# A change to a kernel

A Trainium2 kernel in Tile. Each change is traced through the code before it is run; then its result is given, and at the end why.

## The inputs

From the reference program:

~~~python
D_MODEL = 1024
BATCH = 1
SEQ = 256
DEPTH = 2
DEC_BATCH = 8
DEC_SEQ = 4
PAST_LEN = 2048
PAGE_SIZE = 128
RET_HEADS = 4
RET_DK = D_MODEL // 8
RET_DV = D_MODEL // 4
RET_QK = RET_HEADS * RET_DK
RET_V = RET_HEADS * RET_DV
HG_HEADS = 8
HG_DK = D_MODEL // HG_HEADS
HG_DV = D_MODEL // HG_HEADS
HG_W = HG_HEADS * HG_DK
LRU_W = D_MODEL
LRU_BLOCKS = 8
LRU_BD = LRU_W // LRU_BLOCKS
CONV_W = 4
LRU_C = 8.0
N_BRANCH = 3
FFN_HIDDEN = 2816
CHUNK = 64
ROPE_BASE = 10000.0
EPS = 1e-6
IN_SPLITS = (RET_QK, RET_QK, RET_V, RET_V, HG_W, HG_W, HG_W, HG_W, LRU_W, LRU_W, N_BRANCH * D_MODEL)
IN_WIDTH = sum(IN_SPLITS)
kernel_name = "hybrid_retention_hgrn2_rglru_decode_step"
_first_inputs = setup_inputs
_narrow_inputs = setup_inputs
~~~

The reference program's inputs, by name, type and shape:

~~~text
x_prompt: float32 [1, 256, 1024]
x_sample: float32 [8, 4, 1024]
state_ret: float32 [2, 8, 4, 128, 256]
state_hgrn: float32 [2, 8, 8, 128, 128]
state_lru: float32 [2, 8, 1024]
state_conv: float32 [2, 8, 3, 1024]
ffn1_norm: float32 [2, 1024]
ffn1_w_gate: float32 [2, 1024, 2816]
ffn1_w_up: float32 [2, 1024, 2816]
ffn1_w_down: float32 [2, 2816, 1024]
mix_norm: float32 [2, 1024]
w_in: float32 [2, 1024, 12288]
merge_bias: float32 [2, 3, 1024]
w_ret_o: float32 [2, 1024, 1024]
hgrn_lb_logits: float32 [2, 1024]
hgrn_norm: float32 [2, 1024]
w_hgrn_o: float32 [2, 1024, 1024]
conv_w: float32 [2, 4, 1024]
conv_b: float32 [2, 1024]
lru_w_a: float32 [2, 8, 128, 128]
lru_b_a: float32 [2, 1024]
lru_w_x: float32 [2, 8, 128, 128]
lru_b_x: float32 [2, 1024]
lru_lambda: float32 [2, 1024]
w_lru_o: float32 [2, 1024, 1024]
w_mix_out: float32 [2, 1024, 1024]
ffn2_norm: float32 [2, 1024]
ffn2_w_gate: float32 [2, 1024, 2816]
ffn2_w_up: float32 [2, 1024, 2816]
ffn2_w_down: float32 [2, 2816, 1024]
final_norm: float32 [1024]
~~~

## The kernel

This version passes the check below.

~~~python
import math
from contextlib import ExitStack
import numpy as np
import concourse.bacc as _bacc
import concourse.bass as bass
import concourse.tile as _tile
from concourse import mybir
from concourse._compat import with_exitstack
from concourse.bass_utils import run_bass_kernel_spmd as _run
F32 = mybir.dt.float32
F32R = mybir.dt.float32r
U32 = mybir.dt.uint32
AF = mybir.ActivationFunctionType
ALU = mybir.AluOpType
PSUM = bass.MemoryType.PSUM
P = 128
DEPTH = 2
D = 1024
NC = D // P
TP = 256
NB = 8
DS = 4
TS = NB * DS
T = TP + TS
FFN = 2816
NF = FFN // P
RH = 4
HH = 8
PAST = 2048
EPS = 1e-6
LP = 3 + TP + NB * (3 + DS)
LY = LP - 3
LS = 3 + TP
WB = 13
MAXACT = 3
LOOK = 2
NRAW = 5
EVAC = 200
DOWN = ((0, 8), (8, 15), (15, 22))
LEVELS = (1, 2, 4, 8, 16, 32, 64)
C_QR, C_KR, C_VR, C_GR = 0, 4, 8, 16
C_QH, C_FH, C_IH, C_GH = 24, 32, 40, 48
C_XL, C_GL, C_GATE = 56, 64, 72
PLAN = (
    ["H0", "X0", "X1", "X2", "X3", "H1", "X4", "X5", "X6", "X7", "H2", "R0", "H3"]
    + [f"GL{n}" for n in range(NC)] + ["H4"]
    + [f"T2{n}" for n in range(NC)] + ["H5"]
    + [f"OL{n}" for n in range(NC)]
    + ["H6", "R1", "H7", "R2", "R3"]
    + [f"GH{n}" for n in range(NC)] + [f"T1{n}" for n in range(NC)] + [f"OH{n}" for n in range(NC)]
    + [f"GR{n}" for n in range(NC)] + [f"T0{n}" for n in range(NC)] + [f"OR{n}" for n in range(NC)]
    + [f"OM{n}" for n in range(NC)]
)
def units_of(item):
    kind, n = item[:-1], int(item[-1])
    if kind == "H":
        return [("in", C_FH + n), ("in", C_QH + n), ("in", C_IH + n)]
    if kind == "R":
        return [("in", C_QR + n), ("in", C_KR + n), ("in", C_VR + 2 * n), ("in", C_VR + 2 * n + 1)]
    base = {"X": C_XL, "GL": C_GL, "GH": C_GH, "GR": C_GR,
            "T0": C_GATE, "T1": C_GATE + 8, "T2": C_GATE + 16}
    if kind in base:
        return [("in", base[kind] + n)]
    return [({"OL": "lru", "OH": "hgrn", "OR": "ret", "OM": "mix"}[kind], n)]
ORDER = [u for item in PLAN for u in units_of(item)]
PARAMS = {}
NPAR = 0
for _nm, _n in (
    ("ffn1_norm", 8), ("mix_norm", 8), ("ffn2_norm", 8), ("merge_bias", 24),
    ("hgrn_lb_logits", 8), ("hgrn_norm", 8), ("conv_w", 32), ("conv_b", 8),
    ("lru_b_a", 8), ("lru_b_x", 8), ("lru_lambda", 8),
):
    for _l in range(DEPTH):
        PARAMS[_nm, _l] = NPAR
        NPAR += _n
PARAMS["final_norm"] = NPAR
NPAR += 8
@with_exitstack
def tile_hybrid(ctx: ExitStack, tc, i, o):
    nc = tc.nc
    cp = ctx.enter_context(tc.tile_pool(name="cp", bufs=1))
    wrp = ctx.enter_context(tc.tile_pool(name="wrp", bufs=5))
    wsp = ctx.enter_context(tc.tile_pool(name="wsp", bufs=3))
    slp = ctx.enter_context(tc.tile_pool(name="slp", bufs=56))
    smp = ctx.enter_context(tc.tile_pool(name="smp", bufs=2))
    pacc = ctx.enter_context(tc.tile_pool(name="pacc", bufs=3, space=PSUM))
    pmix = ctx.enter_context(tc.tile_pool(name="pmix", bufs=5, space=PSUM))
    sets = {AF.Sigmoid: 2, AF.Sqrt: 3, AF.Exp: 6, AF.Ln: 6, AF.Silu: 18, AF.Gelu_apprx_tanh: 11, AF.Tanh: 0}
    groups = {"set": None, "cur": [], "prev": []}
    def order(ins):
        for p in groups["prev"]:
            tc.add_manual_dep(ins, p.name, mybir.DependencyInfo(
                mybir.DependencyClass.NoSync, mybir.DependencyReason.DATA), reason="table order")
        groups["cur"].append(ins)
    def act(out, src, func, table=None, **kw):
        s = sets.get(func) if table is None else table
        if s is not None and s != groups["set"]:
            groups["prev"], groups["cur"], groups["set"] = groups["cur"], [], s
            if s == 6:
                ld = nc.scalar.preload_act_table_set("natural_log_exp_and_others").ins
                order(ld)
                groups["prev"], groups["cur"] = [ld], []
        r = nc.scalar.activation(out, src, func, **kw)
        if s is not None:
            order(r.ins)
        return r
    tt = nc.vector.tensor_tensor
    stt = nc.vector.scalar_tensor_tensor
    mm = nc.tensor.matmul
    uid = [0]
    def nm(s):
        uid[0] += 1
        return f"{s}_{uid[0]}"
    def chunks(dt=F32, n=NC, w=T):
        return [slp.tile([P, LP], dt, tag="chunk", name=nm("chunk"))[:, :w] for _ in range(n)]
    def small(shape, dt=F32, tag="z", bufs=2):
        return smp.tile(shape, dt, tag=tag, name=nm(tag), bufs=bufs)
    def mixps():
        return pmix.tile([P, 512], F32, tag="mix", name=nm("mix"))
    def accps():
        return pacc.tile([P, 512], F32, tag="acc", name=nm("acc"))
    x = cp.tile([P, NC, T], F32, name="x")
    par = cp.tile([P, NPAR], F32, name="par")
    nc.sync.dma_start(par, i["params"])
    for n in range(0, NC, 2):
        nc.sync.dma_start(x[:, n : n + 2, :], i["x"][:, n : n + 2, :])
    consts = {}
    def const(name, shape, dt=F32):
        t = cp.tile(list(shape), dt, name="c_" + name)
        nc.gpsimd.dma_start(t, i[name])
        consts[name] = t
        return t
    ones = cp.tile([P, P], F32, name="ones")
    nc.vector.memset(ones, 1.0)
    eps = cp.tile([P, 1], F32, name="eps")
    nc.vector.memset(eps, EPS)
    onec = cp.tile([P, 1], F32, name="onec")
    nc.vector.memset(onec, 1.0)
    dsamp = const("dsamp", (TS, RH, TS))
    lmask = const("lmask", (P, 5, 64))
    ident = const("ident", (P, P))
    qdec = const("qdec", (P, RH, TS))
    kdec = const("kdec", (P, RH, 2))
    kdecs = const("kdecs", (96, RH))
    bmask = const("bmask", (96, NB))
    fold = const("fold", (64, TS))
    qms = []
    for j in range(1):
        qm = cp.tile([P, NB * 68], F32R, name=f"qm{j}")
        nc.gpsimd.memset(qm.bitcast(F32), 0.0)
        qms.append(qm)
    qmi = [0]
    def pcol(name, l=None, n=0, w=1):
        c = PARAMS[(name, l)] if l is not None else PARAMS[name]
        return par[:, c + n : c + n + w]
    stream = []
    for l in range(DEPTH):
        for w in (1, 2):
            if w == 2:
                stream += [(i["wmx"][l, j], NC) for j in range(len(ORDER))]
            stream += [(i[f"wgu{w}"][l, m, u], NC) for m in range(NF) for u in range(2)]
            for m in range(NC):
                for k0, k1 in DOWN:
                    stream.append((i[f"wd{w}"][l, m, :, k0 * P : k1 * P], k1 - k0))
    pos = {"load": 0, "split": 0}
    raws, splits = [], []
    def split(raw, n, pool, tags, bufs):
        hi = pool.tile([P, n, P], F32R, tag=tags[0], name=nm(tags[0]), bufs=bufs)
        lo = pool.tile([P, n, P], F32R, tag=tags[1], name=nm(tags[1]), bufs=bufs)
        act(hi, raw, AF.Copy)
        tt(lo, raw, hi.bitcast(F32), ALU.subtract)
        return hi, lo
    def next_w():
        while pos["split"] < len(stream) and len(splits) <= LOOK:
            while pos["load"] < len(stream) and len(raws) < NRAW:
                src, n = stream[pos["load"]]
                pos["load"] += 1
                raw = wrp.tile([P, NC * P], F32, tag="wr", name=nm("wr"))
                nc.sync.dma_start(raw[:, : n * P], src)
                raws.append((raw, n))
            raw, n = raws.pop(0)
            pos["split"] += 1
            wh = wsp.tile([P, NC, P], F32R, tag="wh", name=nm("wh"))
            wl = wsp.tile([P, NC, P], F32R, tag="wl", name=nm("wl"))
            rv = raw[:, : n * P].rearrange("p (k c) -> p k c", k=n)
            act(wh[:, :n, :], rv, AF.Copy)
            tt(wl[:, :n, :], rv, wh[:, :n, :].bitcast(F32), ALU.subtract)
            splits.append((wh, wl))
        return splits.pop(0)
    def gemm(ps, wh, wl, n, xh, xl, k0, first, last):
        for k in range(n):
            st = first and k == 0
            sp = last and k == n - 1
            mm(ps, wh[:, k, :], xh[k0 + k], start=st, stop=False)
            mm(ps, wh[:, k, :], xl[k0 + k], start=False, stop=False)
            mm(ps, wl[:, k, :], xh[k0 + k], start=False, stop=sp)
    def evac():
        return tc.high_priority(offset=EVAC)
    def post_x(n, gname, l, nx):
        xh, xl, ss = nx
        g = pcol(gname, l, n)
        act(xh[n], x[:, n, :], AF.Copy, scale=g)
        stt(xl[n], x[:, n, :], g, xh[n].bitcast(F32), op0=ALU.mult, op1=ALU.subtract)
        sum_sq(n, ss)
    def sum_sq(n, ss):
        if n == 0:
            act(ss, x[:, n, :], AF.Square)
        else:
            sq = small([P, T], tag="w", bufs=WB)
            act(sq, x[:, n, :], AF.Square)
            tt(ss, ss, sq, ALU.add)
    def new_norm():
        return chunks(F32R), chunks(F32R), small([P, T], tag="ss", bufs=2)
    def rstd_from(ps, scale, tag="w"):
        r = small([P, T], tag=tag, bufs=WB if tag == "w" else 2)
        act(r, ps, AF.Sqrt, bias=eps, scale=scale)
        nc.vector.reciprocal(r, r)
        return r
    def norm_rstd(ss):
        ps = accps()
        mm(ps[:, :T], ones, ss, start=True, stop=True)
        return rstd_from(ps[:, :T], 1.0 / D, tag="rstd")
    par2 = cp.tile([P, 6, 16], F32, name="par2")
    lam = pcol("lru_lambda", 0, 0, 16)
    ll0 = pcol("hgrn_lb_logits", 0, 0, 8)
    ll1 = pcol("hgrn_lb_logits", 1, 0, 8)
    act(par2[:, 0, :], lam, AF.Abs)
    act(par2[:, 0, :], par2[:, 0, :], AF.Exp, scale=-1.0)
    act(par2[:, 0, :], par2[:, 0, :], AF.Ln, bias=onec)
    nc.vector.tensor_scalar(par2[:, 1, :], lam, -1.0, 0.0, ALU.mult, ALU.max)
    tt(par2[:, 0, :], par2[:, 0, :], par2[:, 1, :], ALU.add)
    nc.vector.tensor_scalar(par2[:, 1, :], par2[:, 0, :], 8.0, None, ALU.mult)
    nc.vector.tensor_scalar(par2[:, 0, :], par2[:, 0, :], -8.0, None, ALU.mult)
    negc, posc = par2[:, 0, :], par2[:, 1, :]
    e0, e1, mx = par2[:, 2, :8], par2[:, 2, 8:], par2[:, 3, :8]
    tt(mx, ll0, ll1, ALU.max)
    tt(e0, ll0, mx, ALU.subtract)
    tt(e1, ll1, mx, ALU.subtract)
    act(par2[:, 2, :], par2[:, 2, :], AF.Exp)
    tt(mx, e0, e1, ALU.add)
    nc.vector.reciprocal(mx, mx)
    tt(e0, e0, mx, ALU.mult)
    tt(e1, e1, mx, ALU.mult)
    lb, oml = par2[:, 4, :8], par2[:, 4, 8:]
    tt(lb, e0, e1, ALU.add)
    tt(lb, lb, e0, ALU.subtract)
    nc.vector.tensor_scalar(oml, lb, -1.0, 1.0, ALU.mult, ALU.add)
    def ffn(l, which, nx, next_norm):
        xh, xl, ss = nx
        rstd = norm_rstd(ss)
        hh, hl = chunks(F32R, NF), chunks(F32R, NF)
        for m in range(NF):
            pg, pu = accps(), accps()
            for u, ps in ((0, pg), (1, pu)):
                wh, wl = next_w()
                gemm(ps[:, :T], wh, wl, NC, xh, xl, 0, True, True)
            with evac():
                zg = small([P, T], tag="z", bufs=4)
                tt(zg, pg[:, :T], rstd, ALU.mult)
                act(zg, zg, AF.Silu)
                zu = small([P, T], tag="z", bufs=4)
                tt(zu, pu[:, :T], rstd, ALU.mult)
                tt(zu, zu, zg, ALU.mult)
                hi, lo = hh[m], hl[m]
                act(hi, zu, AF.Copy)
                tt(lo, zu, hi.bitcast(F32), ALU.subtract)
            pump()
        ny = next_norm()
        for m in range(NC):
            ps = accps()
            for k0, k1 in DOWN:
                wh, wl = next_w()
                for kk in range(k0, k1):
                    a, b, j = hh[kk], hl[kk], kk - k0
                    mm(ps[:, :T], wh[:, j, :], a, start=kk == 0, stop=False)
                    mm(ps[:, :T], wh[:, j, :], b, start=False, stop=False)
                    mm(ps[:, :T], wl[:, j, :], a, start=False, stop=kk == NF - 1)
            with evac():
                stt(x[:, m, :], ps[:, :T], 0.5, x[:, m, :], op0=ALU.mult, op1=ALU.add)
                next_post(m, ny)
            pump()
        return ny
    state = {}
    active, queue, done = [], [], set()
    def start(gen, weight):
        if weight:
            queue.append([gen, weight])
        else:
            active.append([gen, 0])
    def pump():
        while queue and sum(a[1] for a in active) + queue[0][1] <= MAXACT:
            active.append(queue.pop(0))
        for a in list(active):
            try:
                next(a[0])
            except StopIteration:
                active.remove(a)
    def until(key):
        while key not in done:
            assert active or queue
            pump()
    def next_post(m, ny):
        gname, l = state["next"]
        if gname is None:
            sum_sq(m, ny[2])
        else:
            post_x(m, gname, l, ny)
    def mixer(l, nx):
        xh, xl, ss = nx
        rstd = norm_rstd(ss)
        seq = iter(ORDER)
        def unit(kind, idx, a, b):
            assert next(seq) == (kind, idx)
            wh, wl = next_w()
            ps = accps()
            gemm(ps[:, :T], wh, wl, NC, a, b, 0, True, True)
            return ps[:, :T]
        src = {"a": xh, "b": xl, "n": 0}
        na, nb = chunks(F32R), chunks(F32R)
        def renorm():
            for n in range(NC):
                w = small([P, T], tag="w", bufs=WB)
                stt(w, x[:, n, :], pcol("mix_norm", l, n), rstd, op0=ALU.mult, op1=ALU.mult)
                put_y(w, na, nb, n)
                if n % 3 == 2:
                    yield
        def unit_in(c):
            if src["n"] == 4:
                src["a"], src["b"] = na, nb
            src["n"] += 1
            return unit("in", c, src["a"], src["b"])
        def normed():
            return src["n"] > 4
        def zin(c):
            ps = unit_in(c)
            if normed():
                return ps
            with evac():
                z = small([P, T], tag="z", bufs=4)
                tt(z, ps, rstd, ALU.mult)
            return z
        def zsb(c):
            z = zin(c)
            if normed():
                t = small([P, T], tag="z", bufs=4)
                with evac():
                    act(t, z, AF.Copy)
                return t
            return z
        def put_y(y, yh, yl, n):
            act(yh[n], y, AF.Copy)
            tt(yl[n], y, yh[n].bitcast(F32), ALU.subtract)
        def seqs(a):
            return a.rearrange("p (b t) -> p b t", t=7)
        xx = chunks(F32, NC, LP)
        xcw = chunks(F32, NC, LP)
        xc = [a[:, :LY] for a in xcw]
        rr = chunks(F32, NC, LY)
        ii = chunks(F32, NC, LY)
        h0 = small([P, NC, NB], tag="h0", bufs=1)
        nc.gpsimd.dma_start(h0, i["state_lru"][l])
        cv0 = small([P, NC, NB, 3], tag="cv0", bufs=1)
        nc.gpsimd.dma_start(cv0, i["state_conv"][l])
        cr = small([P, T], tag="cr", bufs=1)
        sr = small([P, T], tag="sr", bufs=1)
        nc.gpsimd.dma_start(cr, i["cosc"])
        nc.gpsimd.dma_start(sr, i["sinc"])
        cvo = small([P, NC, 1 + NB, 3], tag="cvo", bufs=1)
        def lru_in(n):
            xn, xcn = xx[n], xc[n]
            xs = seqs(xn[:, LS:])
            lw = small([P, 2, P], tag="lw")
            nc.gpsimd.dma_start(lw, i["lru_w"][l, n])
            nc.gpsimd.memset(xn[:, 0:3], 0.0)
            nc.gpsimd.tensor_copy(xs[:, :, 0:3], cv0[:, n])
            ps = unit_in(C_XL + n)
            psv = ps[:, TP:].rearrange("p (b t) -> p b t", t=DS)
            with evac():
                if normed():
                    act(xn[:, 3:LS], ps[:, :TP], AF.Copy)
                    act(xs[:, :, 3:7], psv, AF.Copy)
                else:
                    tt(xn[:, 3:LS], ps[:, :TP], rstd[:, :TP], ALU.mult)
                    tt(xs[:, :, 3:7], psv, rstd[:, TP:].rearrange("p (b t) -> p b t", t=DS), ALU.mult)
            nc.gpsimd.tensor_copy(cvo[:, n, 0, :], xn[:, TP:LS])
            nc.gpsimd.tensor_copy(cvo[:, n, 1:, :], xs[:, :, 4:7])
            cw = PARAMS["conv_w", l]
            act(xcn, xn[:, 0:LY], AF.Identity, scale=par[:, cw + n : cw + n + 1], bias=pcol("conv_b", l, n))
            for t in range(1, 4):
                stt(xcn, xn[:, t : t + LY], par[:, cw + 8 * t + n : cw + 8 * t + n + 1], xcn,
                    op0=ALU.mult, op1=ALU.add)
            start(lru_gates(n, lw), weight=0)
            pump()
        def lru_gates(n, lw):
            yield
            for wi, dst, bias in ((0, rr, "lru_b_a"), (1, ii, "lru_b_x")):
                pl = mixps()
                mm(pl[:, :LY], lw[:, wi, :], xc[n], start=True, stop=True)
                act(dst[n], pl[:, :LY], AF.Sigmoid, bias=pcol(bias, l, n))
            tt(ii[n], ii[n], xc[n], ALU.mult)
        aa = [a[:, :LY] for a in xx]
        hs = xc
        lro = small([P, NC, 1 + NB], tag="lro", bufs=1)
        def lru_scan():
            yield
            yield
            nc.sync.dma_start(o["conv"][l], cvo)
            for n in range(NC):
                c = l * 8 + n
                act(aa[n], rr[n], AF.Exp, table=0, scale=negc[:, c : c + 1])
                act(rr[n], rr[n], AF.Tanh, scale=posc[:, c : c + 1])
            for n in range(NC):
                act(xc[n], aa[n], AF.Square)
                stt(rr[n], xc[n], 1.0, rr[n], op0=ALU.add, op1=ALU.mult)
                if n % 4 == 3:
                    yield
            yield
            for n in range(NC):
                act(rr[n], rr[n], AF.Sqrt)
            yield
            for n in range(NC):
                tt(ii[n], ii[n], rr[n], ALU.mult)
                nc.gpsimd.memset(aa[n][:, LS - 1 : LY : 7], 0.0)
                nc.gpsimd.tensor_copy(ii[n][:, LS - 1 : LY : 7], h0[:, n])
                nc.vector.tensor_tensor_scan(hs[n], aa[n], ii[n], 0.0, ALU.mult, ALU.add)
                nc.gpsimd.tensor_copy(lro[:, n, 0:1], hs[n][:, TP - 1 : TP])
                nc.gpsimd.tensor_copy(lro[:, n, 1:], hs[n][:, LS + 3 : LY : 7])
                done.add(("hs", l, n))
                if n % 2:
                    yield
            nc.sync.dma_start(o["lru"][l], lro)
        def replicate(z):
            zr = small([P, 96], tag="zrep", bufs=4)
            act(zr.rearrange("p (r t) -> p r t", r=3),
                z[:, TP:].unsqueeze(1).broadcast_to((P, 3, TS)), AF.Copy)
            return zr
        def tokens(z, zr):
            pt = mixps()
            for c in range(2):
                nc.tensor.transpose(pt[:, c * P : (c + 1) * P], z[:, c * P : (c + 1) * P], ident)
            nc.tensor.transpose(pt[:96, 2 * P : 3 * P], zr, ident)
            return pt
        def stack_v(z, zr, vT, vs, v1):
            pt = tokens(z, zr)
            act(vT, pt[:, : 2 * P].rearrange("p (c d) -> p c d", c=2), AF.Copy)
            act(vs, pt[:TS, 2 * P : 3 * P], AF.Copy)
            act(v1, pt[:96, 2 * P : 3 * P], AF.Copy)
            tt(v1[32:64], pt[32:64, 2 * P : 3 * P], v1[32:64].bitcast(F32), ALU.subtract)
        def sample_q(qs):
            qm = qms[0]
            qd = qm.rearrange("p (b c) -> p b c", c=68)
            q3 = qs.rearrange("p (b t) -> p b t", t=DS)
            act(qd[:, :, 0:DS], q3, AF.Copy)
            tt(qd[:, :, TS : TS + DS], q3, qd[:, :, 0:DS].bitcast(F32), ALU.subtract)
        def split_s(st):
            return [split(st[:, 4 * g : 4 * g + 4, :], 4, smp, ("sh", "sl"), 2) for g in range(2)]
        def sample_mm(pq, j, sp, ats, vs):
            qm = qms[0]
            dv = slice(j * P, (j + 1) * P)
            for b in range(NB):
                sh, sl = sp[b // 4]
                qb = qm[:, b * 64 : (b + 1) * 64]
                mm(pq[:64, dv], qb, sh[:, b % 4, :], start=b == 0, stop=False)
                if b == NB - 1:
                    mm(pq[:TS, dv], ats, vs, start=False, stop=False)
                mm(pq[:64, dv], qb, sl[:, b % 4, :], start=False, stop=b == NB - 1)
        def sample_out(pq, w):
            os_ = small([64, 2 * P], tag="os", bufs=2)
            act(os_[:, :w], pq[:64, :w], AF.Copy)
            return os_
        def bmasked(k1):
            km = small([96, NB, P], F32R, tag="km", bufs=1)
            tt(km, k1.bitcast(F32).unsqueeze(1).broadcast_to((96, NB, P)),
               bmask.unsqueeze(2).broadcast_to((96, NB, P)), ALU.mult)
            return km
        oh = chunks()
        def hgrn_head(h, f, k, q, qt, zv, zr):
            vT, vs = vtiles()
            v1 = small([96, P], F32R, tag="v1h", bufs=3)
            st = small([P, NB, P], tag="st", bufs=3)
            nc.gpsimd.dma_start(st, i["state_hgrn"][l, h])
            stack_v(zv, zr, vT, vs, v1)
            pd = mixps()
            for c in range(2):
                b0 = (1 - c) * P
                mm(pd[:, c * P : (c + 1) * P], k[:, b0 : b0 + P], q[:, b0 : b0 + P], start=True, stop=True)
            mm(pd[:TS, TP:T], k[:, TP:], q[:, TP:], start=True, stop=True)
            at = small([P, 3 * P], tag="at", bufs=2)
            ats = small([TS, TS], tag="ats", bufs=3)
            tt(at[:, : 2 * P].rearrange("p (c x) -> p c x", c=2), pd[:, : 2 * P].rearrange("p (c x) -> p c x", c=2),
               ident.unsqueeze(1).broadcast_to((P, 2, P)), ALU.mult)
            tt(ats, pd[:TS, TP:T], ident[:TS, :TS], ALU.mult)
            tot = f
            tots = small([P, T], tag="w", bufs=WB)
            toff = 0
            for li, hw in enumerate(LEVELS):
                if hw > 1:
                    yield
                if hw == 2 * DS:
                    pq = mixps()
                    sample_mm(pq, 0, sp, ats, vs)
                    os_ = sample_out(pq, P)
                w = T if hw < DS else TP
                pl = mixps()
                for c in range(2):
                    if hw >= 32:
                        break
                    b0 = (1 - c) * P
                    rv = qt[:, b0 : b0 + P].rearrange("p (n u j) -> p n u j", u=2, j=hw)[:, :, 1, :]
                    mm(pl[:, c * 64 : (c + 1) * 64], k[:, b0 : b0 + P], rv, start=True, stop=True)
                if hw >= 32:
                    for s0 in range(0, P, 2 * hw):
                        for c in range(2):
                            b0 = (1 - c) * P + s0
                            mm(pl[s0 : s0 + hw, c * hw : (c + 1) * hw], k[:, b0 : b0 + hw],
                               qt[:, b0 + hw : b0 + 2 * hw], start=True, stop=True)
                        act(at[s0 : s0 + hw, : 2 * P].rearrange("p (c x) -> p c x", c=2)[:, :, s0 + hw : s0 + 2 * hw],
                            pl[s0 : s0 + hw, : 2 * hw].rearrange("p (c x) -> p c x", c=2), AF.Copy)
                else:
                    av = at[:, : 2 * P].rearrange("p (c n u j) -> p c n u j", c=2, u=2, j=hw)[:, :, :, 1, :]
                    mv = lmask[:, li, :].rearrange("p (n j) -> p n j", j=hw).bitcast(U32)
                    nc.vector.copy_predicated(
                        av, mv.unsqueeze(1).broadcast_to((P, 2, 64 // hw, hw)),
                        pl[:, :P].rearrange("p (c n j) -> p c n j", c=2, j=hw))
                if hw < DS:
                    rv = qt[:, TP:].rearrange("p (n u j) -> p n u j", u=2, j=hw)[:, :, 1, :]
                    mm(pl[:TS, P : P + 16], k[:, TP:], rv, start=True, stop=True)
                    av = ats.rearrange("p (n u j) -> p n u j", u=2, j=hw)[:, :, 1, :]
                    nc.vector.copy_predicated(
                        av, lmask[:TS, li, :16].rearrange("p (n j) -> p n j", j=hw).bitcast(U32),
                        pl[:TS, P : P + 16].rearrange("p (n j) -> p n j", j=hw))
                nb = w // (2 * hw)
                tv = tot[:, : 2 * nb].rearrange("p (n u) -> p n u", u=2)
                qv = qt[:, :w].rearrange("p (n u j) -> p n u j", u=2, j=hw)[:, :, 1, :]
                kv = k[:, :w].rearrange("p (n u j) -> p n u j", u=2, j=hw)[:, :, 0, :]
                tt(qv, qv, tv[:, :, 0].unsqueeze(2).broadcast_to((P, nb, hw)), ALU.mult)
                tt(kv, kv, tv[:, :, 1].unsqueeze(2).broadcast_to((P, nb, hw)), ALU.mult)
                nt = tots[:, toff : toff + nb]
                toff += nb
                tt(nt, tv[:, :, 0], tv[:, :, 1], ALU.mult)
                tot = nt
                if hw == 2:
                    tot4 = nt
                    sample_q(qt[:, TP:])
                    sp = split_s(st)
            yield
            pl = mixps()
            mm(pl[:, :P], k[:, :P], qt[:, P : 2 * P], start=True, stop=True)
            act(at[:, 2 * P :], pl[:, :P], AF.Copy)
            nc.vector.tensor_scalar(k[:, :P], k[:, :P], tot[:, 1:2], None, ALU.mult)
            kr = replicate(k)
            yield
            po = mixps()
            mm(po[:, :TP], vT[:, 0, :], at[:, P:], start=True, stop=False)
            mm(po[:, P:TP], vT[:, 1, :], at[:, :P], start=False, stop=True)
            mm(po[:, TP:T], os_[:, :P], fold, start=True, stop=True)
            sq = small([P, T], tag="w", bufs=WB)
            act(sq, po[:, :T], AF.Square)
            act(oh[h], po[:, :T], AF.Copy)
            pt = tokens(k, kr)
            kT = small([P, 2, P], tag="kT")
            act(kT, pt[:, : 2 * P].rearrange("p (c d) -> p c d", c=2), AF.Copy)
            k1 = small([96, P], F32R, tag="k1")
            act(k1, pt[:96, 2 * P : 3 * P], AF.Copy)
            tt(k1[64:96], pt[64:96, 2 * P : 3 * P], k1[64:96].bitcast(F32), ALU.subtract)
            km = bmasked(k1)
            yield
            pr = mixps()
            mm(pr[:, :T], ones, sq, start=True, stop=True)
            r = rstd_from(pr[:, :T], 1.0 / P)
            stt(oh[h], oh[h], pcol("hgrn_norm", l, h), r, op0=ALU.mult, op1=ALU.mult)
            done.add(("oh", l, h))
            pst = mixps()
            for c in range(2):
                mm(pst[:, :P], kT[:, c, :], vT[:, c, :], start=c == 0, stop=c == 1)
            so = small([P, P], tag="so")
            act(so, pst[:, :P], AF.Copy)
            nc.sync.dma_start(o["hgrn_p"][l, h], so)
            for g in range(2):
                yield
                pu = mixps()
                for b in range(4):
                    mm(pu[:, b * P : (b + 1) * P], km[:, 4 * g + b, :], v1, start=True, stop=True)
                for b in range(4):
                    bb = 4 * g + b
                    stt(st[:, bb, :], st[:, bb, :], tot4[:, 64 + bb : 65 + bb], pu[:, b * P : (b + 1) * P],
                        op0=ALU.mult, op1=ALU.add)
            nc.sync.dma_start(o["hgrn_s"][l, h], st)
        def do_h(h):
            while queue:
                pump()
            zf = zin(C_FH + h)
            f = small([P, T], tag="w", bufs=WB)
            k = small([P, T], tag="w", bufs=WB)
            with evac():
                act(f, zf, AF.Sigmoid)
                act(k, zf, AF.Sigmoid, scale=-1.0)
            if l > 0:
                nc.vector.tensor_scalar(f, f, oml[:, h : h + 1], lb[:, h : h + 1], ALU.mult, ALU.add)
                nc.vector.tensor_scalar(k, k, oml[:, h : h + 1], None, ALU.mult)
            pump()
            zq = zin(C_QH + h)
            q = small([P, T], tag="w", bufs=WB)
            with evac():
                act(q, zq, AF.Sigmoid)
                tt(q, q, zq, ALU.mult)
            qt = small([P, T], tag="w", bufs=WB)
            tt(qt, q, f, ALU.mult)
            pump()
            zv = zsb(C_IH + h)
            zr = replicate(zv)
            start(hgrn_head(h, f, k, q, qt, zv, zr), weight=1)
            pump()
        merged = chunks()
        yhl = {br: None for br in range(3)}
        gts = {}
        def outputs(br):
            if yhl[br] is None:
                yhl[br] = (chunks(F32R), chunks(F32R))
            return yhl[br]
        def do_gl(n):
            until(("hs", l, n))
            yh, yl = outputs(2)
            ps = zin(C_GL + n)
            z = small([P, T], tag="z", bufs=4)
            with evac():
                act(z, ps, AF.Gelu_apprx_tanh)
            y = small([P, T], tag="w", bufs=WB)
            tt(y[:, :TP], z[:, :TP], hs[n][:, :TP], ALU.mult)
            hv = seqs(xcw[n][:, LS:])[:, :, :DS]
            tt(y[:, TP:].rearrange("p (b t) -> p b t", t=DS), z[:, TP:].rearrange("p (b t) -> p b t", t=DS),
               hv, ALU.mult)
            put_y(y, yh, yl, n)
        def do_gate(br, n):
            if n == 0:
                gts[br] = chunks()
            g = gts[br][n]
            ps = unit_in(C_GATE + 8 * br + n)
            with evac():
                act(g, ps, AF.Sigmoid, bias=pcol("merge_bias", l, 8 * br + n))
        orr = chunks()
        def rotary(c):
            ps = unit_in(c)
            z = small([P, T], tag="w", bufs=WB)
            with evac():
                t = small([P, T], tag="w", bufs=WB)
                tt(z, ps, cr, ALU.mult)
                tt(t[0:64], ps[64:128], sr[64:128], ALU.mult)
                tt(t[64:128], ps[0:64], sr[0:64], ALU.mult)
            tt(z, z, t, ALU.add)
            return z
        def ret_head(h, q, k, kr, vv, v1):
            sts = []
            for j in range(2):
                st = small([P, NB, P], tag="st", bufs=3)
                nc.gpsimd.dma_start(st, i["state_ret"][l, h, j])
                sts.append(st)
            dm = small([P, TP], tag="dm", bufs=1)
            nc.gpsimd.dma_start(dm, i["dmask"][h])
            qd = small([P, TS], tag="qd")
            tt(qd, q[:, TP:], qdec[:, h, :], ALU.mult)
            sample_q(qd)
            sp = split_s(sts[0])
            yield
            psc = mixps()
            mm(psc[:, :TP], k[:, :P], q[:, :TP], start=True, stop=True)
            mm(psc[:, TP : TP + P], k[:, P : 2 * P], q[:, P : 2 * P], start=True, stop=True)
            mm(psc[:TS, 384 : 384 + TS], k[:, TP:], q[:, TP:], start=True, stop=True)
            at = small([P, 3 * P], tag="at", bufs=2)
            ats = small([TS, TS], tag="ats", bufs=3)
            tt(at[:, :TP], psc[:, :TP], dm, ALU.mult)
            tt(at[:, TP:], psc[:, TP : TP + P], dm[:, :P], ALU.mult)
            tt(ats, psc[:TS, 384 : 384 + TS], dsamp[:, h, :], ALU.mult)
            yield
            pq = mixps()
            sample_mm(pq, 0, sp, ats, vv[0][1])
            sp = split_s(sts[1])
            yield
            sample_mm(pq, 1, sp, ats, vv[1][1])
            os_ = sample_out(pq, 2 * P)
            yield
            sqs = []
            for j in range(2):
                dv = slice(j * P, (j + 1) * P)
                po = mixps()
                mm(po[:, :TP], vv[j][0][:, 0, :], at[:, :TP], start=True, stop=False)
                mm(po[:, P:TP], vv[j][0][:, 1, :], at[:, TP:], start=False, stop=True)
                mm(po[:, TP:T], os_[:, dv], fold, start=True, stop=True)
                sq = small([P, T], tag="w", bufs=WB)
                act(sq, po[:, :T], AF.Square)
                act(orr[2 * h + j], po[:, :T], AF.Copy)
                sqs.append(sq)
            tt(sqs[0], sqs[0], sqs[1], ALU.add)
            yield
            pr = mixps()
            mm(pr[:, :T], ones, sqs[0], start=True, stop=True)
            r = rstd_from(pr[:, :T], 1.0 / (2 * P))
            for j in range(2):
                tt(orr[2 * h + j], orr[2 * h + j], r, ALU.mult)
            done.add(("or", l, h))
            yield
            pt = tokens(k, kr)
            kT = small([P, 2, P], tag="kT")
            for c in range(2):
                act(kT[:, c, :], pt[:, c * P : (c + 1) * P], AF.Copy, scale=kdec[:, h, c : c + 1])
            k1 = small([96, P], F32R, tag="k1")
            act(k1, pt[:96, 2 * P : 3 * P], AF.Copy, scale=kdecs[:, h : h + 1])
            stt(k1[64:96], pt[64:96, 2 * P : 3 * P], kdecs[64:96, h : h + 1], k1[64:96].bitcast(F32),
                op0=ALU.mult, op1=ALU.subtract)
            km = bmasked(k1)
            yield
            pst = mixps()
            for j in range(2):
                for c in range(2):
                    mm(pst[:, j * P : (j + 1) * P], kT[:, c, :], vv[j][0][:, c, :], start=c == 0, stop=c == 1)
            dec4 = math.exp(4.0 * math.log1p(-(2.0 ** (-5.0 - h))))
            for j in range(2):
                so = small([P, P], tag="so")
                act(so, pst[:, j * P : (j + 1) * P], AF.Copy)
                nc.sync.dma_start(o["ret_p"][l, h, j], so)
            for g in range(4):
                yield
                pu = mixps()
                for b in range(2):
                    mm(pu[:, b * TP : (b + 1) * TP], km[:, 2 * g + b, :], v1.rearrange("p j d -> p (j d)"),
                       start=True, stop=True)
                pv = pu.rearrange("p (b j d) -> p b j d", b=2, j=2)
                for j in range(2):
                    sv = sts[j][:, 2 * g : 2 * g + 2, :]
                    stt(sv, sv, dec4, pv[:, :, j, :], op0=ALU.mult, op1=ALU.add)
            for j in range(2):
                nc.sync.dma_start(o["ret_s"][l, h, j], sts[j])
        def do_r(h):
            q = rotary(C_QR + h)
            pump()
            k = rotary(C_KR + h)
            kr = replicate(k)
            pump()
            while queue:
                pump()
            vv = [vtiles() for _ in range(2)]
            v1 = small([96, 2, P], F32R, tag="v1r", bufs=2)
            for j in range(2):
                zv = zsb(C_VR + 2 * h + j)
                zr = replicate(zv)
                start(ret_v(zv, zr, *vv[j], v1[:, j, :]), weight=0)
                pump()
            start(ret_head(h, q, k, kr, vv, v1), weight=2)
        def ret_v(zv, zr, vT, vs, v1):
            yield
            stack_v(zv, zr, vT, vs, v1)
        def vtiles():
            return small([P, 2, P], tag="vT", bufs=5), small([TS, P], tag="vs", bufs=5)
        def do_g(br, cg, oo, n):
            until(("oh", l, n) if br == 1 else ("or", l, n // 2))
            yh, yl = outputs(br)
            ps = zin(cg + n)
            z = small([P, T], tag="z", bufs=4)
            with evac():
                act(z, ps, AF.Silu)
            tt(z, z, oo[n], ALU.mult)
            put_y(z, yh, yl, n)
        mhl = {}
        def do_o(br, kind, n):
            yh, yl = outputs(br)
            ps = unit(kind, n, yh, yl)
            with evac():
                if br == 2:
                    tt(merged[n], ps, gts[br][n], ALU.mult)
                    return
                tm = small([P, T], tag="w", bufs=WB)
                tt(tm, ps, gts[br][n], ALU.mult)
                tt(merged[n], merged[n], tm, ALU.add)
                if br == 0:
                    if n == 0:
                        mhl[0] = (chunks(F32R), chunks(F32R))
                    put_y(merged[n], *mhl[0], n)
        def do_mix(n):
            if n == 0:
                mhl[1] = new_norm()
            ps = unit("mix", n, *mhl[0])
            with evac():
                tt(x[:, n, :], ps, x[:, n, :], ALU.add)
                post_x(n, "ffn2_norm", l, mhl[1])
        run = {
            "H": do_h, "R": do_r, "GL": do_gl, "OM": do_mix,
            "GH": lambda n: do_g(1, C_GH, oh, n), "GR": lambda n: do_g(0, C_GR, orr, n),
            "T0": lambda n: do_gate(0, n), "T1": lambda n: do_gate(1, n), "T2": lambda n: do_gate(2, n),
            "OL": lambda n: do_o(2, "lru", n), "OH": lambda n: do_o(1, "hgrn", n), "OR": lambda n: do_o(0, "ret", n),
        }
        def do_x(n):
            lru_in(n)
            if n == NC - 1:
                start(lru_scan(), weight=0)
        run["X"] = do_x
        start(renorm(), weight=0)
        for item in PLAN:
            run[item[:-1]](int(item[-1]))
            if item[0] not in "HRX":
                pump()
        return mhl[1]
    nx = new_norm()
    for n in range(NC):
        post_x(n, "ffn1_norm", 0, nx)
    for l in range(DEPTH):
        state["next"] = ("mix_norm", l)
        nx = ffn(l, 1, nx, new_norm)
        nx = mixer(l, nx)
        if l + 1 < DEPTH:
            state["next"] = ("ffn1_norm", l + 1)
            nx = ffn(l, 2, nx, new_norm)
        else:
            state["next"] = (None, None)
            nx = ffn(l, 2, nx, lambda: (None, None, small([P, T], tag="ss", bufs=2)))
    while active or queue:
        pump()
    rstd = norm_rstd(nx[2])
    for n in range(NC):
        yo = small([P, T], tag="z", bufs=4)
        stt(yo, x[:, n, :], pcol("final_norm", None, n), rstd, op0=ALU.mult, op1=ALU.mult)
        nc.sync.dma_start(o["y"][:, n, :], yo)
def shape_constants():
    pos = np.concatenate([np.arange(TP), PAST + np.arange(TS) % DS]).astype(np.float32)
    half = P // 2
    inv = np.power(np.float32(10000.0), -np.arange(0, P, 2, dtype=np.float32) / np.float32(P)).astype(np.float32)
    ang = (inv[:, None] * pos[None, :]).astype(np.float32).astype(np.float64)
    cosc = np.concatenate([np.cos(ang), np.cos(ang)], 0)
    sinc = np.concatenate([np.sin(ang), -np.sin(ang)], 0)
    assert half * 2 == P
    lg = np.log1p(-np.exp2(-5.0 - np.arange(RH)))
    scale = P ** -0.5
    s = np.arange(P)[:, None]
    t = np.arange(TP)[None, :]
    dm = [np.where(t >= s, np.exp(g * np.maximum(t - s, 0)) * scale, 0.0) for g in lg]
    dmask = np.stack(dm, 0)
    a = np.arange(TS)
    ok = (a[:, None] // DS == a[None, :] // DS) & (a[None, :] >= a[:, None])
    dsamp = np.stack([np.where(ok, np.exp(g * np.maximum(a[None, :] - a[:, None], 0)) * scale, 0.0) for g in lg], 1)
    qdec = np.broadcast_to(np.stack([np.exp(g * (a % DS + 1.0)) for g in lg], 0)[None], (P, RH, TS))
    tok = np.arange(TP).reshape(2, P)
    kdec = np.stack([np.exp(g * (TP - 1.0 - tok)) * scale for g in lg], 0).transpose(2, 0, 1)
    kdecs = np.stack([np.exp(g * (DS - 1.0 - np.arange(96) % DS)) * scale for g in lg], 1)
    bmask = (np.arange(96)[:, None] % TS // DS == np.arange(NB)[None, :]).astype(np.float32)
    lm = np.zeros((P, 5, 64), np.float32)
    for li, hw in enumerate(LEVELS[:5]):
        c = np.arange(64)
        tt_ = (c // hw) * 2 * hw + hw + c % hw
        sr = np.arange(P)
        m = (sr[:, None] // (2 * hw) == tt_[None, :] // (2 * hw)) & (sr[:, None] % (2 * hw) < hw)
        lm[:, li, :] = m
    ident = np.eye(P)
    fold = (np.arange(64)[:, None] % TS == np.arange(TS)[None, :]).astype(np.float32)
    out = dict(fold=fold, cosc=cosc, sinc=sinc, dmask=dmask, dsamp=dsamp, lmask=lm, ident=ident,
               qdec=qdec, kdec=kdec, kdecs=kdecs, bmask=bmask)
    return {k: np.ascontiguousarray(v, dtype=np.float32) for k, v in out.items()}
def pack(inputs):
    a = {k: np.asarray(v) for k, v in inputs.items()}
    f = {}
    xt = np.concatenate([a["x_prompt"][0], a["x_sample"].reshape(TS, D)], 0)
    f["x"] = xt.T.reshape(NC, P, T).transpose(1, 0, 2)
    for w in (1, 2):
        g = a[f"ffn{w}_w_gate"].reshape(DEPTH, NC, P, NF, P)
        u = a[f"ffn{w}_w_up"].reshape(DEPTH, NC, P, NF, P)
        gu = np.stack([g, u], 0)
        f[f"wgu{w}"] = gu.transpose(1, 4, 0, 3, 2, 5).reshape(DEPTH, NF, 2, P, NC * P)
        d = a[f"ffn{w}_w_down"].reshape(DEPTH, NF, P, NC, P)
        f[f"wd{w}"] = d.transpose(0, 3, 2, 1, 4).reshape(DEPTH, NC, P, NF * P)
    src = {"in": "w_in", "lru": "w_lru_o", "hgrn": "w_hgrn_o", "ret": "w_ret_o", "mix": "w_mix_out"}
    wmx = np.empty((DEPTH, len(ORDER), P, NC, P), a["w_in"].dtype)
    for j, (kind, n) in enumerate(ORDER):
        wmx[:, j] = a[src[kind]][:, :, n * P : (n + 1) * P].reshape(DEPTH, NC, P, P).transpose(0, 2, 1, 3)
    f["wmx"] = wmx.reshape(DEPTH, len(ORDER), P, NC * P)
    par = np.empty((P, NPAR), np.float32)
    for key, c in PARAMS.items():
        v = a[key[0]][key[1]] if isinstance(key, tuple) else a[key]
        v = v.reshape(-1, P).T
        par[:, c : c + v.shape[1]] = v
    f["params"] = par
    f["lru_w"] = np.stack([a["lru_w_a"], a["lru_w_x"]], 3)
    f["state_ret"] = a["state_ret"].reshape(DEPTH, NB, RH, P, 2, P).transpose(0, 2, 4, 3, 1, 5)
    f["state_hgrn"] = a["state_hgrn"].transpose(0, 2, 3, 1, 4)
    f["state_lru"] = a["state_lru"].reshape(DEPTH, NB, NC, P).transpose(0, 3, 2, 1)
    f["state_conv"] = a["state_conv"].reshape(DEPTH, NB, 3, NC, P).transpose(0, 4, 3, 1, 2)
    f.update(shape_constants())
    return {k: np.ascontiguousarray(v) for k, v in f.items()}
OUTS = {
    "y": (P, NC, T),
    "ret_p": (DEPTH, RH, 2, P, P),
    "ret_s": (DEPTH, RH, 2, P, NB, P),
    "hgrn_p": (DEPTH, HH, P, P),
    "hgrn_s": (DEPTH, HH, P, NB, P),
    "lru": (DEPTH, P, NC, 1 + NB),
    "conv": (DEPTH, P, NC, 1 + NB, 3),
}
def unpack(r):
    y = r["y"].transpose(1, 0, 2).reshape(D, T).T
    lru = r["lru"].transpose(0, 3, 2, 1).reshape(DEPTH, 1 + NB, D)
    conv = r["conv"].transpose(0, 3, 4, 2, 1).reshape(DEPTH, 1 + NB, 3, D)
    out = (
        y[:TP].reshape(1, TP, D),
        y[TP:].reshape(NB, DS, D),
        r["ret_p"].transpose(0, 1, 3, 2, 4).reshape(DEPTH, 1, RH, P, 2 * P),
        r["ret_s"].transpose(0, 4, 1, 3, 2, 5).reshape(DEPTH, NB, RH, P, 2 * P),
        r["hgrn_p"].reshape(DEPTH, 1, HH, P, P),
        r["hgrn_s"].transpose(0, 3, 1, 2, 4),
        lru[:, :1],
        lru[:, 1:],
        conv[:, :1],
        conv[:, 1:],
    )
    return tuple(np.ascontiguousarray(v) for v in out)
def kernel(**inputs):
    feed = pack(inputs)
    nc = _bacc.Bacc("TRN2", target_bir_lowering=False, num_devices=1)
    ins = {
        k: nc.dram_tensor("in_" + k, list(v.shape), mybir.dt.from_np(v.dtype), kind="ExternalInput").ap()
        for k, v in feed.items()
    }
    outs = {k: nc.dram_tensor("out_" + k, list(s), F32, kind="ExternalOutput").ap() for k, s in OUTS.items()}
    with _tile.TileContext(nc) as tc:
        tile_hybrid(tc, ins, outs)
    nc.finalize()
    r = _run(nc, [{"in_" + k: v for k, v in feed.items()}], core_ids=[0])
    return unpack({k: np.asarray(r.results[0]["out_" + k]) for k in OUTS})
~~~

## The check

Each version is built for the chip and then run in the instruction-level simulator with its race detector on. The run must end, and the outputs must be finite and agree with the reference within bounds. A version can fail by a data race, a semaphore race, a deadlock, NaN or inf, wrong values, a read of memory that it has not written, or a refusal by the build. The simulator fills memory that was never written with NaN and refuses most reads of bytes that still belong to an earlier tile. Tile gives a tile its slot at its first write; tiles of one tag take their slots in the order in which the code first writes them, while other ready work may be reordered; a deadlock over slots is found when the kernel is built.

## Change 1, to the kernel above

~~~diff
--- before.py
+++ after.py
@@ -213,8 +213,12 @@
         return chunks(F32R), chunks(F32R), small([P, T], tag="ss", bufs=2)
     def rstd_from(ps, scale, tag="w"):
         r = small([P, T], tag=tag, bufs=WB if tag == "w" else 2)
-        act(r, ps, AF.Sqrt, bias=eps, scale=scale)
-        nc.vector.reciprocal(r, r)
+        if tag == "w":
+            act(r, ps, AF.Ln, bias=eps, scale=scale)
+            act(r, r, AF.Exp, scale=-0.5)
+        else:
+            act(r, ps, AF.Sqrt, bias=eps, scale=scale)
+            nc.vector.reciprocal(r, r)
         return r
     def norm_rstd(ss):
         ps = accps()
@@ -247,13 +251,14 @@
     nc.vector.tensor_scalar(oml, lb, -1.0, 1.0, ALU.mult, ALU.add)
     def ffn(l, which, nx, next_norm):
         xh, xl, ss = nx
-        rstd = norm_rstd(ss)
         hh, hl = chunks(F32R, NF), chunks(F32R, NF)
         for m in range(NF):
             pg, pu = accps(), accps()
             for u, ps in ((0, pg), (1, pu)):
                 wh, wl = next_w()
                 gemm(ps[:, :T], wh, wl, NC, xh, xl, 0, True, True)
+            if m == 0:
+                rstd = norm_rstd(ss)
             with evac():
                 zg = small([P, T], tag="z", bufs=4)
                 tt(zg, pg[:, :T], rstd, ALU.mult)
@@ -307,7 +312,6 @@
             post_x(m, gname, l, ny)
     def mixer(l, nx):
         xh, xl, ss = nx
-        rstd = norm_rstd(ss)
         seq = iter(ORDER)
         def unit(kind, idx, a, b):
             assert next(seq) == (kind, idx)
@@ -320,7 +324,7 @@
         def renorm():
             for n in range(NC):
                 w = small([P, T], tag="w", bufs=WB)
-                stt(w, x[:, n, :], pcol("mix_norm", l, n), rstd, op0=ALU.mult, op1=ALU.mult)
+                stt(w, x[:, n, :], pcol("mix_norm", l, n), src["r"], op0=ALU.mult, op1=ALU.mult)
                 put_y(w, na, nb, n)
                 if n % 3 == 2:
                     yield
@@ -328,7 +332,11 @@
             if src["n"] == 4:
                 src["a"], src["b"] = na, nb
             src["n"] += 1
-            return unit("in", c, src["a"], src["b"])
+            ps = unit("in", c, src["a"], src["b"])
+            if src["n"] == 1:
+                src["r"] = norm_rstd(ss)
+                start(renorm(), weight=0)
+            return ps
         def normed():
             return src["n"] > 4
         def zin(c):
@@ -337,7 +345,7 @@
                 return ps
             with evac():
                 z = small([P, T], tag="z", bufs=4)
-                tt(z, ps, rstd, ALU.mult)
+                tt(z, ps, src["r"], ALU.mult)
             return z
         def zsb(c):
             z = zin(c)
@@ -380,8 +388,8 @@
                     act(xn[:, 3:LS], ps[:, :TP], AF.Copy)
                     act(xs[:, :, 3:7], psv, AF.Copy)
                 else:
-                    tt(xn[:, 3:LS], ps[:, :TP], rstd[:, :TP], ALU.mult)
-                    tt(xs[:, :, 3:7], psv, rstd[:, TP:].rearrange("p (b t) -> p b t", t=DS), ALU.mult)
+                    tt(xn[:, 3:LS], ps[:, :TP], src["r"][:, :TP], ALU.mult)
+                    tt(xs[:, :, 3:7], psv, src["r"][:, TP:].rearrange("p (b t) -> p b t", t=DS), ALU.mult)
             nc.gpsimd.tensor_copy(cvo[:, n, 0, :], xn[:, TP:LS])
             nc.gpsimd.tensor_copy(cvo[:, n, 1:, :], xs[:, :, 4:7])
             cw = PARAMS["conv_w", l]
@@ -793,7 +801,6 @@
             if n == NC - 1:
                 start(lru_scan(), weight=0)
         run["X"] = do_x
-        start(renorm(), weight=0)
         for item in PLAN:
             run[item[:-1]](int(item[-1]))
             if item[0] not in "HRX":
~~~

### Trace

1. Hunks in order.
 - `rstd_from`: for tag "w", `Sqrt` plus reciprocal becomes `Ln` then in-place `Exp` with scale -0.5. The "rstd" tag keeps the old form. It touches "w" tiles, a "mix" PSUM tile, `eps` and the table groups.
 - `ffn`: `norm_rstd(ss)` moves from before the loop to after both gemms of m = 0. It touches tags "acc" (3), "rstd" (2) and "ss" (2).
 - `mixer`: the early `rstd` is removed.
 - `renorm`: reads `src["r"]`.
 - `unit_in`: after the first unit it sets `src["r"]` and starts `renorm()`.
 - `zin` and `lru_in`: read `src["r"]`.
 - The old `start(renorm(), weight=0)` before the PLAN loop is removed.

2. Arithmetic of the new root. exp(-0.5·ln(v)) = 1/sqrt(v), with v = scale·sum + 1e-6. The callers with tag "w" are `rstd_from(pr[:, :T], 1.0 / P)` and `rstd_from(pr[:, :T], 1.0 / (2 * P))`. Their sums come from `ones` times squares, so they are at least 0 and v is at least 1e-6. Ln of zero or of a negative value cannot arise, and the lowest logarithm is about -13.8. An fp32 rounding of that value, halved, gives a relative error near 5e-7. The exp tables carry a 400-ULP generation budget against 65536 for sqrt in the Trainium skill's page "ScalarE: Activation LUTs", so the new form does not look coarser on the chip. NaN and a gross error are both ruled out by these ranges.

3. Operand legality. `act(r, ps, AF.Ln, bias=eps, scale=scale)` reads PSUM on ScalarE and writes SBUF fp32, with `eps` a [P,1] tile set by memset. `act(r, r, AF.Exp, scale=-0.5)` has the same form as the par2 line `act(par2[:, 0, :], par2[:, 0, :], AF.Exp, scale=-1.0)`. The second call reads what the first wrote on the same engine. Tile tracks that read after write and supplies the wait. The following `stt` or `tt` on VectorE reads r and is a tracked dependency as well.

4. Do the table groups stay sound? Ln and Exp are both set 6. Suppose the state is 2 (Sigmoid) with cur = [sigmoids]. The Ln call sets prev = [sigmoids], cur = []. It then emits the preload `ld`, and `order(ld)` gives it an edge to every sigmoid. Then prev = [ld], cur = []. Ln gets an edge to ld, and so does Exp, since s equals the current set; cur = [Ln, Exp]. The next Silu takes prev = [Ln, Exp], so it cannot slip between ld and Exp. Functions without a set (Copy, Square, Identity, Abs) may slip in. Copy, identity and abs are named as filler in every set, and square has the 1-ULP budget of the cheap functions; the par2 block already runs Abs beside set 6.

5. A later `act(aa[n], rr[n], AF.Exp, table=0, ...)` may follow set 6. Exp exists in the combined set as well. Tanh then needs its own load, which the build inserts before an activation that lacks its function. The result is correct whichever set Exp ran from.

6. Can the added edges form a cycle? Every `order` edge runs from a later traced instruction to an earlier one, as data edges do. `ld` touches no tile, so it needs no slot. The new path puts two instructions per head into the groups, Ln and Exp, where the old one put in Sqrt alone, plus the ld. Whether the builder treats a repeated preload specially is not in the printed lines; the one existing call shows that an `ld` is accepted as an edge endpoint.

7. FFN acc slots. At m = 0, `pg` and `pu` are first written by the gemms, then the `norm_rstd` tile is third: 3 tiles for 3 slots. Does any of them need a fourth before release? The norm tile's only reader is the Sqrt activation, whose inputs are itself and `eps`. It needs no later acc tile. pg and pu are then evacuated with `rstd`. m = 1's pg takes the first freed slot, after pg0's `tt`. No loop arises. The acc tiles of the previous phase were read by their `stt`, `tt` or `act` earlier in code order.

8. FFN name and tile life. `rstd` is bound inside the loop at m = 0 before `tt(zg, pg[:, :T], rstd, ...)`; m = 1, the middle trips and m = 21 reuse it. The "rstd" tag has two slots: this phase's tile replaces that of two phases back, whose readers all precede it. `ss` has its last read at m = 0. `next_norm()` allocates the next "ss" after the gate loop, so two slots suffice.

9. Does every read of `src["r"]` follow its setting? PLAN begins with H0. `do_h` calls `zin(C_FH)`, then `unit_in`: n goes 0 to 1, `unit` runs, and `src["n"] == 1` sets "r". `zin` then reads it. H0's other two units make n = 2 and 3, and X0 makes n = 4, with `normed()` still false. X0's two `tt` lines read "r", already set. Layer 1 builds a fresh `src` and repeats this.

10. Acc in the mixer: the unit's tile A is live while norm tile B is written and read. That is two of three slots. The norm matmul no longer precedes the gemm on TensorE, but the gemm reads only xh, xl and weights, so neither waits on the other. They sit in different acc tiles, hence different banks, so `start=True` on B clears no bits of A.

11. Is `renorm` complete before X1 switches to `na, nb`? Its steps are n = 0..2, 3..5, 6..7, three pumps. It is started inside H0's first `zin`, before H0's first pump. H0 pumps after f/k, after qt, and after starting the head: three. X0's pump makes a fourth. At X1, src["n"] is 4 and all eight na/nb pairs are already written in code order. The old start preceded H0 as well. The only pumps between the two places are `while queue`, and 22 + 8 pumps of `ffn` precede layer 0 with an empty queue. Layer 1 follows ffn1 again, with the heads long admitted. So the count of three holds.

12. First-write order of "chunk" and "w". f and k come first, then renorm's three w tiles at pump 1, as before, because a generator body runs only when pumped. na/nb also take slots at those pumps. `renorm` still precedes `hgrn_head` in `active`. `put_y` is defined later in `mixer`, but before the PLAN loop calls anything. x is not written until `do_mix`, so renorm's reads remain of the same x.

13. Space: no tile or tag is added; r replaces r.

14. Weighing. The riskiest new access is X1's read of na/nb after the later start of `renorm`; H0's three `pump()` calls against the yields at n = 2 and 5 close it. Next is the third acc tile beside pg and pu, closed by `bufs=3` and its immediate Sqrt reader. What remains is the repeated preload with edges and the unprinted error bound. The forecast is a pass.

Verdict before the run: it passes the check (chance of passing: 88 in 100).

### Result

The version passed the check.

## Why change 1 passed

A near version read memory that it had not written, or went out of bounds:

~~~text
RuntimeError: Attempt to read data for sbuf tensor chunk_408_2537 (id: 375) accessed memory that's potentially conflicting with
  - chunk_54_211 (line 115, id: 74)
~~~

From that version to this one:

~~~diff
--- before.py
+++ after.py
@@ -336,4 +336,5 @@
             if src["n"] == 1:
                 src["r"] = norm_rstd(ss)
+                start(renorm(), weight=0)
             return ps
         def normed():
@@ -803,6 +804,4 @@
         for item in PLAN:
             run[item[:-1]](int(item[-1]))
-            if item == PLAN[0]:
-                start(renorm(), weight=0)
             if item[0] not in "HRX":
                 pump()
~~~

`unit_in` sets `src["a"], src["b"] = na, nb` once `src["n"] == 4`. H0 makes three calls and X0 the fourth, so X1's gemm is the first to read all eight `na` and `nb` chunks. `renorm` writes them in three steps, n = 0..2, 3..5 and 6..7, one per `pump()`. What keeps this right is `start(renorm(), weight=0)` right after H0's first unit. H0's three pumps follow it, so all eight pairs are written, in code order, before X0 ends.

The near version started `renorm` only after `run[...]` had returned for H0, so H0's three pumps had passed. H items get no pump in the PLAN loop, which leaves only the pump inside X0's `lru_in`, and that writes n = 0..2. X1 then reads chunks 3 to 7 with no write traced before it.

The message fits: a read of `chunk_408_2537` hits bytes tied to the earlier `chunk_54_211`, both of tag "chunk". The message names no role, but counting the calls of `nm` up to the first `mixer` gives 404 names before `na`, so `chunk_408` is `na[3]`, the first chunk that the one pump leaves unwritten. The deciding rule is the order of tracing: Tile orders a read after the writes traced before it, and a generator body is traced only when pumped.

The trace in hindsight. The forecast was right. Step 11 decided it: its three steps, three H0 pumps and the switch at X1 recount correctly, and step 14 named this as the riskiest access. Step 9 rightly places `src["r"]` ahead of its reads.

Step 2 is false in "does not look coarser on the chip": it compared generation budgets, 400 against 65536, while the ScalarE page measures a maximum of 165 ULP for exp and 58 for sqrt. Its "near 5e-7" is also off: half an fp32 step at 13.8 is about 4.8e-7, and halved about 2.4e-7.

Step 7 is false where it has the first freed acc slot come after pg0's `tt`: that `tt` reads `rstd`, which comes from the Sqrt that is the norm tile's only reader, so the norm tile can be released first. Its conclusion, that no loop arises, stands.

Step 6 left the builder's handling of a repeated preload open, and step 14 the unprinted error bound. The pass settles both for the build and the simulator; accuracy on a chip is not run.

To carry over. When the start of a generator that writes tiles is moved, count the pumps between the new start and the first traced read of its tiles against the number of steps its yields require.
